# A change to a kernel

A Trainium2 kernel in raw Bass. Each change is traced through the code before it is run; then its result is given, and at the end why.

## The inputs

From the reference program:

~~~python
D_MODEL = 1024
BATCH = 1
SEQ = 256
DEPTH = 2
N_MIXERS = 2
N_MAMBA = (DEPTH + 1) // 2
N_MOBA = DEPTH // 2
SSM_EXPAND = 2
SSM_D_INNER = SSM_EXPAND * D_MODEL
SSM_HEAD_DIM = 64
SSM_HEADS = SSM_D_INNER // SSM_HEAD_DIM
SSM_GROUPS = 8
SSM_HEADS_PER_GROUP = SSM_HEADS // SSM_GROUPS
SSM_STATE = 128
SSM_CONV = 4
SSM_CHUNK = 256
SSM_CONV_DIM = SSM_D_INNER + 2 * SSM_GROUPS * SSM_STATE
SSM_IN_DIM = SSM_D_INNER + SSM_CONV_DIM + SSM_HEADS
ATTN_HEAD_DIM = 64
ATTN_HEADS = D_MODEL // ATTN_HEAD_DIM
MOBA_BLOCK = 256
MOBA_TOPK = 3
MOBA_Q_CHUNK = 16
ALIBI_MAX_BIAS = 8.0
D_FF = 2816
RMS_EPS = 1e-6
N_A_LAYERS = (DEPTH + 1) // 2
N_B_LAYERS = DEPTH // 2
Q_BLOCK = 128
SB_HEADS = 16
SB_HEAD_DIM = D_MODEL // SB_HEADS
DSA_HEADS = 16
DSA_LATENT = 128
DSA_V_DIM = D_MODEL // DSA_HEADS
IDX_HEADS = 8
IDX_DIM = 64
TOPK_MAX = 256
DSA_IN = DSA_HEADS * DSA_LATENT + DSA_LATENT + IDX_HEADS * IDX_DIM + IDX_DIM + IDX_HEADS
NUM_BUCKETS = 32
MAX_DISTANCE = 128
CONV_W = 3
def setup_inputs(seed=0):
    out = dict(first_inputs(seed))
    for name, value in second_inputs(seed + 1).items():
        if name != "x":
            out[name + "_2"] = value
    return out
def setup_inputs(seed=0):
    import zlib
    import numpy as np
    out = dict(_drawn_inputs(seed))
    spreads = {}
    factors = {'ssm_conv_b': 6.287,
     'ssm_d': 5.198,
     'ssm_norm_w': 3.286,
     'ada_b_2': 3.425,
     'norm_mix_2': 3.035,
     'norm_ffn_2': 2.69,
     'dsa_q_norm_2': 8.0,
     'dsa_k_norm_2': 8.0,
     'ffn_conv_b_2': 8.0}
    for name, (base, spread) in spreads.items():
        noise = np.random.default_rng([zlib.crc32(name.encode()), seed]).standard_normal(out[name].shape)
        drawn = base * np.exp(spread * noise) if base else spread * noise
        out[name] = __import__('jax').numpy.asarray(drawn.astype(out[name].dtype))
    for name, factor in factors.items():
        out[name] = (out[name] * factor).astype(out[name].dtype)
    return out
~~~

## The kernel

This version passes the check below. Parts that the changes do not touch are left out, as marked.

~~~python
from contextlib import ExitStack
import numpy as np
import concourse.bass as bass
from concourse import mybir
F32 = mybir.dt.float32
F32R = mybir.dt.float32r
BF16 = mybir.dt.bfloat16
ALU = mybir.AluOpType
ACT = mybir.ActivationFunctionType
AX = mybir.AxisListType
P = 128
T = 256
D = 1024
KT = D // P
DFF = 2816
HD = 64
NFB = DFF // 256
GATE_AT = 1
MODS_OF = {0: (1, 2), 2: (3, 4), 3: (5, 6), 5: (7, 8), 7: (9,)}
MODS_STEP = {"gate": 2, "up": 1, "down": 1}
AHEAD = 2
NRAW = 6
NW = 3
EPS = 1e-6
NEG = -1e30
GONE = -3e38
EXP_LN = "natural_log_exp_and_others"
SILU = "silu_and_others"
STAGES = ["ffn", "mamba", "ffn", "ffn", "moba", "ffn", "sb", "cffn", "dsa", "cffn"]
NJOB = len(STAGES)
RESCALED = 6
GROUP_HEADS = 4
GROUPS = {"ffn": NFB, "cffn": NFB, "mamba": 8, "moba": 4, "sb": 4, "dsa": 4}
NBLK = {"ffn": 3 * NFB, "cffn": 3 * NFB, "mamba": 32, "moba": 16, "sb": 16, "dsa": 15}
PARAM_COLS = [("c", NJOB * 8), ("g", NJOB * 8), ("gfin", 8), ("modb", NJOB * 24), ("wsmall", 8 * 40),
# ... lines 36 to 40 left out
def offsets(cols):
    at, out = 0, {}
# ... lines 43 to 46 left out
PARAMS, NPARAM = offsets(PARAM_COLS)
CONSTS, NCONST = offsets(CONST_COLS)
def constants():
# ... lines 50 to 53 left out
    def put(name, v):
        at, n = CONSTS[name]
# ... lines 56 to 76 left out
def mod_parts(st, n, step):
    jobs = MODS_OF.get(st, ())
    at = 4 * (n - (2 if st == 0 else 1)) + {"gate": 0, "up": 2, "down": 3}[step]
# ... lines 80 to 83 left out
class Plan:
    def __init__(self, stages):
        self.stages = stages
# ... lines 87 to 90 left out
        for st, kind in enumerate(stages):
# ... lines 92 to 96 left out
        for name in total:
            for st in range(len(stages)):
                self.base[name].setdefault(st, 0)
            self.base[name][len(stages)] = total[name]
        self.total = total
    def steps(self, st, kind):
        g = GROUPS[kind]
        out = {"fold": 4, "mods": 1, "modv": 1, "pair": 3, "xup": 8, "sq": 8, "ss": 1, "ln": 1, "rstd": 1,
               "t": 8, "hhi": 8, "hlo": 8, "zero": 1, "ahi": 0, "alo": 0}
        if st == RESCALED:
            out |= {"sq": 16, "ln": 2, "rstd": 2, "ms2": 4, "xfin": 8}
        if kind in ("ffn", "cffn"):
            out |= {"silu": g, "mul": g, "ahi": g, "alo": g}
# ... lines 110 to 116 stand in the diff
        if kind in ("moba", "sb", "dsa"):
            out |= {"sc": 4 * g, "qev": g, "lg": 4 * g, "ptp": 4 * g, "ptc": 4 * g, "pv": 2 * g,
                    "ahi": 2 * g, "alo": 2 * g}
        if kind in ("moba", "sb"):
            out |= {"kev": g, "vev": g}
        if kind in ("moba", "dsa"):
            out |= {"mx": 4 * g, "nm": 4 * g, "ex": 4 * g, "rc": 4 * g, "prs": 4 * g}
# ... lines 124 to 130 stand in the diff
class Steps:
    def __init__(self, eng, plan, sems):
        self.eng, self.plan, self.sems = eng, plan, sems
# ... lines 134 to 139 left out
    def inc(self, name, ins):
        ins.then_inc(self.sems[name], 1)
        self.plan.tally[name] = self.plan.tally.get(name, 0) + self.trips
        return ins
    def wait(self, name, st, i=0, a=0, b=0):
        v = self.plan.base[name][st] + b + 1
        v = i * a + v if a else v
        if isinstance(v, int) and v <= 0:
            return
        self.eng.wait_ge(self.sems[name], v)
    def block(self, st, i=0, a=0, b=0):
        return self.plan.first[st] + b + i * a
def build(nc, weights, mods, params, consts, xin, out, stages=None):
    stages = stages or STAGES
    plan = Plan(stages)
    NST = len(stages)
    with ExitStack() as ctx:
        def sb(name, shape, dt=F32):
            return ctx.enter_context(nc.sbuf_tensor(name, shape, dt))
        raw = [sb(f"raw{s}", [P, 2048]) for s in range(NRAW)]
# ... lines 160 to 165 stand in the diff
        work3 = work[:, :].rearrange("p (k t) -> p k t", k=KT)
# ... lines 167 to 176 stand in the diff
        ws_hi = sb("ws_hi", [P, 8 * 40], F32R)
        ws_lo = sb("ws_lo", [P, 8 * 40], F32R)
        small = sb("small", [P, 4])
        cact = sb("cact", [P, NJOB * 8])
        rstd = sb("rstd", [P, T])
# ... lines 182 to 193 left out
        bank = [ctx.enter_context(nc.psum_tensor(f"bank{n}", [P, 512], F32)) for n in range(8)]
# ... lines 195 to 198 left out
        sems = {n: sem(n) for n in list(plan.total) + ["blk", "whi", "wlo", "macc", "const", "cact", "xst", "mo", "go", "gmods"]}
# ... lines 200 to 212 left out
        def par_(name, at=0, n=None):
            o, w = PARAMS[name]
            return par[:, o + at:o + at + (w if n is None else n)]
        def con_(name, rows=P):
            o, w = CONSTS[name]
            return con[0:rows, o:o + w]
        ident_b, below_b, above_b = conb[:, 0:P], conb[:, P:2 * P], conb[:, 2 * P:3 * P]
        zero_b = conb[:, 3 * P:4 * P]
        eps_c, eps128_c, one_c = small[:, 0:1], small[:, 1:2], small[:, 2:3]
# ... lines 222 to 224 left out
        rstd2 = mix[:, 2048:2304]
# ... lines 226 to 235 left out
        sqt = view(4352, 2, T)
        dtt, nac, dv, de, dw, dl, dm = (mix[:, 5248 + 64 * n:5312 + 64 * n] for n in range(7))
# ... lines 238 to 243 stand in the diff
        VB = view(1536, 2, T)
        PT = view(2048, 2, 384)
        mxt, nmx, sums, rcp = (mix[:, 2816 + 8 * n:2824 + 8 * n] for n in range(4))
        S = work[:, 0:1536].rearrange("p (h c) -> p h c", h=4)
# ... lines 248 to 251 left out
        wi = view(1800, 2, 8)
# ... lines 253 to 264 left out
        def _(eng):
            k = Steps(eng, plan, sems)
            for n in range(KT):
                if n >= 4:
                    eng.wait_ge(sems["mo"], n - 3)
                eng.dma_start(first_mod[n % 4], mods[n][:, 0:2048]).then_inc(s_mo[n % 4], 16)
# ... lines 271 to 278 left out
            def load_mod(q):
                if q < 16 * (NST - 1):
                    if q < 4:
                        eng.wait_ge(sems["fold"], 4)
# ... lines 283 to 285 left out
                    eng.dma_start(modw[q % 4], mods[KT + q // 2][:, half * 1536:(half + 1) * 1536]).then_inc(s_modw[q % 4], 16)
# ... lines 287 to 298 left out
            for m in range(KT):
                eng.wait_ge(sems["xup"], plan.base["xup"][NST - 1] + m + 1)
# ... lines 301 to 303 left out
        def _(eng):
# ... lines 305 to 308 left out
            def start():
# ... lines 310 to 315 left out
                eng.activation(ws_hi[:, :], par_("wsmall"), ACT.Copy).then_inc(sems["const"], 1)
# ... lines 317 to 319 left out
            def gate_weights(rnd):
# ... lines 321 to 324 left out
                for n in range(4):
                    eng.dma_start(gatew[:, n, :], mods[4 * rnd + n][:, 2048:3072]).then_inc(s_gate, 16)
# ... lines 327 to 334 left out
            def rs(out_, in_, scale, eps, name, st, i=0, a=0, b=0):
                k.inc(name[0], eng.activation(out_, in_, ACT.Ln, bias=eps, scale=scale))
                k.wait(name[0], st, i, a, b)
                return k.inc(name[1], eng.activation(out_, out_, ACT.Exp, scale=-0.5))
            def norm(st):
                eng.preload_act_table_set(EXP_LN)
                final = st == RESCALED
                for m in range(KT):
                    if st:
                        k.wait("xup", st - 1, b=m)
                    elif m == 0:
                        eng.wait_ge(s_in, 16)
                    k.inc("sq", eng.activation(work3[:, m, :], x[:, m, :], ACT.Square))
                    if final:
                        k.inc("sq", eng.activation(sq2[:, m, :], x[:, m, :], ACT.Square, scale=par_("gfin", m, 1)))
                if st == 0:
                    start()
                k.wait("ss", st)
                rs(rstd[:, :], bank[6][:, 0:T], 1.0 / D, eps_c, ("ln", "rstd"), st)
                if final:
                    k.wait("ms2", st, b=1)
                    rs(rstd2, rstd2, 1.0 / D, eps_c, ("ln", "rstd"), st, b=1)
                for m in range(KT):
                    k.wait("t", st, b=m)
                    k.inc("hhi", eng.activation(h_hi[:, m, :], work3[:, m, :], ACT.Identity,
                                                bias=modv[:, st, m:m + 1]))
            def ffn(st):
# ... lines 362 to 371 left out
                def hi(i, a, b):
                    final = i == NFB - 1
# ... lines 374 to 387 left out
            def cffn(st):
# ... lines 389 to 409 left out
                def hi(i, a, b):
                    final = i == NFB - 1
# ... lines 412 to 428 left out
            def mamba(st):
                def timestep():
                    k.wait("dta", st, b=0)
                    k.inc("dtx", eng.activation(de, dv, ACT.Abs))
                    k.wait("dtx", st, b=0)
                    k.inc("dtx", eng.activation(de, de, ACT.Exp, scale=-1.0))
                    k.wait("dta", st, b=1)
# ... lines 436 to 456 left out
                def body(i, a, b):
# ... lines 458 to 467 left out
                    k.wait("tap", st, i, 6, 2)
# ... lines 469 to 472 left out
                    k.wait("tap", st, i, 6, 5)
# ... lines 474 to 500 left out
            def heads(st, kind):
# ... lines 502 to 555 left out
                def body(i, a, b, more):
# ... lines 557 to 569 left out
                    if kind == "dsa":
                        evac("qev2", Q[:, 2:4, :], bank[5])
                        k.wait("qev2", st, i, 1, 0)
# ... lines 573 to 630 left out
            def sparse_front(st):
# ... lines 632 to 636 left out
                k.wait("pre", st, b=0)
                k.inc("ksq", eng.activation(qsq[0][:, 0:T], latT, ACT.Square))
                k.wait("relv", st)
# ... lines 640 to 651 left out
                for h in range(8):
                    k.wait("ix", st, b=h)
                    if h >= 2:
                        k.wait("isc", st, b=h - 1)
                    k.inc("rel", eng.activation(R[:, h % 2, :], bank[4 + h % 2][:, 0:384], ACT.Relu))
                k.wait("ltp", st)
                k.inc("ltc", eng.activation(ltok, bank[7][:, 0:T].rearrange("p (a t) -> p a t", **two), ACT.Copy))
                eng.wait_ge(s_rel, 32)
            programs = {"ffn": ffn, "cffn": cffn, "mamba": mamba, "moba": lambda st: heads(st, "moba"),
                        "sb": lambda st: heads(st, "sb"), "dsa": lambda st: heads(st, "dsa")}
            for st, kind in enumerate(stages):
                norm(st)
                if kind in ("ffn", "cffn"):
                    eng.preload_act_table_set(SILU)
                programs[kind](st)
        @block.vector
        def _(eng):
            k = Steps(eng, plan, sems)
            eng.memset(eps_c, EPS)
            eng.memset(eps128_c, EPS * P)
            eng.memset(one_c, 1.0)
            eng.memset(zero_b, 0.0)
            def more_constants():
                eng.wait_ge(s_con, 16)
                eng.tensor_scalar(below_b, con_("tri"), 1.0, -NEG, ALU.subtract, ALU.mult).then_inc(sems["xst"], 1)
                eng.wait_ge(sems["const"], 1)
                eng.tensor_tensor(ws_lo[:, :], par_("wsmall"), ws_hi[:, :], ALU.subtract).then_inc(sems["xst"], 1)
# ... lines 679 to 685 left out
            def fold(j, n):
# ... lines 687 to 693 left out
                else:
                    k.wait("fold", j, b=n - 2)
                    k.inc("fold", eng.tensor_reduce(folded[j % 3][:, f],
                                                    flat.rearrange("p (b c) -> p b c", c=32), AX.X, ALU.add))
            def gather(st, n, step):
# ... lines 699 to 702 left out
                for q in mod_parts(st, n, step):
                    m, c = macc[:, 1536 * (q % 2):1536 * (q % 2 + 1)], cact[:, KT + q // 2:KT + q // 2 + 1]
                    eng.wait_ge(s_modw[q % 4], 16 * (q // 4) + 16)
                    if q % 16 < 2:
                        k.wait("fold", q // 16, b=q % 2)
# ... lines 708 to 713 left out
            def first_gate(rnd):
# ... lines 715 to 723 left out
                if rnd:
# ... lines 725 to 727 left out
                    eng.tensor_reduce(gfold, gtr.rearrange("p (b c) -> p b c", c=32), AX.X,
                                      ALU.add).then_inc(sems["go"], 1)
            def tiles(st, c0, c1, at):
                sums = bank[7][:, at:at + 4 * (c1 - c0)].rearrange("p (c j) -> p c j", j=4)
                for j in range(4):
                    r = slice(32 * j, 32 * j + 32)
                    ins = eng.tensor_tensor(modv[r, st, c0:c1], sums[r, :, j],
                                            par_("modb", 24 * st + c0, c1 - c0)[r, :], ALU.add)
                return ins
            def modulation(st):
                k.wait("mods", st)
                mv = modv[:, st, :]
                ins = tiles(st, 0, 24 if st else 16, 0)
                ins.then_inc(sems["xst"], 1)
                eng.wait_ge(sems["xst"], 2 + 2 * st + 1)
                if st and stages[st] == "ffn":
                    eng.tensor_scalar(mv[:, 16:24], mv[:, 16:24], 0.5, None, ALU.mult)
                eng.tensor_scalar(gs[:, st, :], mv[:, 8:16], 1.0, None, ALU.add).then_inc(sems["xst"], 1)
                eng.wait_ge(sems["xst"], 2 + 2 * st + 2)
                k.inc("modv", eng.tensor_tensor(gs[:, st, :], gs[:, st, :], par_("g", 8 * st, 8), ALU.mult))
            def norm(st):
                final = st == RESCALED
                k.wait("rstd", st)
                r = rstd[:, :]
                if final:
                    k.inc("ms2", eng.tensor_tensor(rstd2, rstd[:, :], rstd[:, :], ALU.mult))
                    k.wait("ms2", st)
                    k.inc("ms2", eng.tensor_tensor(rstd2, rstd2, bank[6][:, T:2 * T], ALU.mult))
                    k.inc("ms2", eng.tensor_tensor(gs[:, st, :], gs[:, st, :], par_("gfin"), ALU.mult))
                    k.wait("rstd", st, b=1)
                    k.wait("ms2", st, b=2)
                    r = rstd2
                    k.inc("ms2", eng.tensor_tensor(r, r, rstd[:, :], ALU.mult))
                    k.wait("ms2", st, b=3)
                k.wait("modv", st)
                for m in range(KT):
                    k.inc("t", eng.scalar_tensor_tensor(out=work3[:, m, :], in0=x[:, m, :],
                                                        scalar=gs[:, st, m:m + 1], in1=r,
                                                        op0=ALU.mult, op1=ALU.mult))
                for m in range(KT):
                    k.wait("hhi", st, b=m)
                    k.inc("hlo", eng.scalar_tensor_tensor(
                        out=h_lo[:, m, :], in0=work3[:, m, :], scalar=modv[:, st, m:m + 1],
                        in1=h_hi[:, m, :], op0=ALU.add, op1=ALU.subtract))
                if final:
                    for m in range(KT):
                        k.inc("xfin", eng.scalar_tensor_tensor(
                            out=x[:, m, :], in0=x[:, m, :], scalar=par_("gfin", m, 1), in1=rstd[:, :],
                            op0=ALU.mult, op1=ALU.mult))
                if st == 0:
                    split(0, b=-1)
            def residual(st):
                if st == 0:
                    eng.wait_ge(sems["gmods"], 1)
                    tiles(0, 16, 24, 96).then_inc(sems["go"], 1)
                    eng.wait_ge(sems["go"], KT + 3)
                    eng.tensor_scalar(modv[:, 0, 16:24], modv[:, 0, 16:24], 0.5, None,
                                      ALU.mult).then_inc(sems["go"], 1)
                    eng.wait_ge(sems["go"], KT + 4)
                token = stages[st] == "mamba"
                if token:
                    k.wait("rs2", st, b=1)
                for pair in range(4):
                    if pair == 2:
                        split(st, b=NBLK[stages[st]] - 1)
                    if pair < 3:
                        k.wait("pair", st, b=pair)
                    else:
                        eng.wait_ge(sems["blk"], plan.first[st] + NBLK[stages[st]])
                    two = (2 * pair, 2 * pair + 1)
                    if token:
                        for m in two:
                            k.inc("xr", eng.tensor_tensor(work3[:, m, :], acc(m), r2, ALU.mult))
                    for m in two:
                        if token:
                            k.wait("xr", st, b=m)
                        k.inc("xup", eng.scalar_tensor_tensor(
                            out=x[:, m, :], in0=work3[:, m, :] if token else acc(m),
                            scalar=modv[:, st, 16 + m:17 + m], in1=x[:, m, :], op0=ALU.mult, op1=ALU.add))
            def ffn(st):
# ... lines 808 to 816 left out
                def lo(i):
                    final = i == NFB - 1
# ... lines 819 to 836 left out
            def cffn(st):
# ... lines 838 to 840 left out
                def taps(i, up):
                    b, dst = bank[5 if up else 4], cu if up else cg
                    k.wait("cid", st, i, 2, up)
# ... lines 844 to 862 left out
                def lo(i):
                    final = i == NFB - 1
# ... lines 865 to 880 left out
            def mamba(st):
                two = dict(a=2)
# ... lines 883 to 888 stand in the diff
                        step[0] += 1
# ... lines 890 to 896 stand in the diff
                    k.wait("dtx", st, b=2)
                    dt_step(eng.tensor_scalar(dw, dw, 1.0, None, ALU.subtract))
                    dt_step(eng.tensor_scalar(dm, dw, 0.0, None, ALU.is_equal))
                    dt_step(eng.tensor_tensor(dw, dw, dm, ALU.add))
                    dt_step(eng.reciprocal(dw, dw))
                    dt_step(eng.tensor_tensor(dl, dl, dm, ALU.add))
                    dt_step(eng.tensor_tensor(dl, dl, dw, ALU.mult))
                    dt_step(eng.tensor_tensor(dl, dl, de, ALU.mult))
                    dt_step(eng.scalar_tensor_tensor(out=dtt, in0=dv, scalar=0.0, in1=dl, op0=ALU.max, op1=ALU.add))
                    k.wait("dtx", st, b=3)
# ... lines 907 to 911 left out
                def cum():
                    k.wait("acp", st)
                    k.inc("acv", eng.tensor_scalar(nac, bank[6][:, T:T + 64], -1.0, None, ALU.mult))
                    eng.tensor_copy(acg[:, 0:T], bank[6][0:64, 0:T])
                    k.inc("acv", eng.tensor_copy(acg[:, T:384], bank[6][0:64, P:T]))
                    k.wait("acv", st, b=1)
# ... lines 918 to 920 left out
                    k.inc("acv", eng.tensor_tensor(acT[lo, T:384], bank[6][lo, P:T], acg[lo, T:384], ALU.subtract))
                def taps(i, which, dst, b):
                    k.wait("cid", st, i, 2, which)
                    for n, tap in enumerate((2, 1, 0)):
                        lag = 3 - tap
                        if n:
                            k.wait("tap", st, i, 6, 3 * which + n - 1)
# ... lines 928 to 953 left out
                def y_squares(i):
                    k.wait("ysq", st, i, 1, -1)
                    k.wait("sq0", st)
# ... lines 957 to 965 left out
                def body(i, a, b):
                    more = i > 0
# ... lines 968 to 983 left out
                    else:
                        cum()
                        k.wait("acv", st, b=2)
# ... lines 987 to 1014 left out
            def heads(st, kind):
# ... lines 1016 to 1100 left out
                out_lo(n, 0)
                arg(n, 2)
                arg(n, 3)
# ... lines 1104 to 1116 stand in the diff
                                                     op0=ALU.mult, op1=ALU.mult))
                split(st, b=2)
                k.wait("wiv", st)
                for h in range(8):
                    k.wait("rel", st, b=h)
                    k.wait("isc", st, b=h)
                    for c0, c1, tt in ((0, 128, 0), (128, 384, 1)):
                        ins = eng.scalar_tensor_tensor(out=isc[:, c0:c1], in0=R[:, h % 2, c0:c1],
                                                       scalar=wi[:, tt, h:h + 1], in1=isc[:, c0:c1],
# ... lines 1126 to 1130 left out
                for r in range(8):
                    for tt, (c0, c1) in enumerate(((0, 128), (128, 384))):
                        if r:
                            k.wait("top", st, b=4 * r - 2 + tt)
                        k.inc("top", eng.max(v8[tt], (wk if r else isc)[:, c0:c1]))
                    for tt, (c0, c1) in enumerate(((0, 128), (128, 384))):
                        k.wait("top", st, b=4 * r + tt)
# ... lines 1138 to 1145 left out
            for n in range(KT):
# ... lines 1147 to 1149 left out
                else:
                    eng.wait_ge(sems["mo"], n)
                    ins = eng.scalar_tensor_tensor(out=macc[:, 0:2048], in0=first_mod[n % 4], scalar=cact[:, n:n + 1],
                                                   in1=macc[:, 0:2048], op0=ALU.mult, op1=ALU.add)
                ins.then_inc(sems["mo"], 1)
            for n in range(4):
                fold(0, n)
            more_constants()
            split(0, b=-2)
            modulation(0)
# ... lines 1160 to 1168 stand in the diff
            def begin(st, i, a, b):
                eng.wait_ge(sems["wlo"], k.block(st, i, a, b) + 1)
                s = k.block(st, 0 if a % NW == 0 else i, a, b) % NW
                return [w[s][:, :] for w in (w_hi, w_lo)]
            def three(dst, ah, al, bh, bl, start, stop, skip=False):
                eng.matmul(dst, ah, bh, start=start, stop=False, skip_group_check=skip)
                eng.matmul(dst, ah, bl, start=False, stop=False, skip_group_check=skip)
                return eng.matmul(dst, al, bh, start=False, stop=stop, skip_group_check=skip)
            def gemm(dst, st, i=0, a=0, b=0, tokens=False, first=False):
                hi, lo = [w.rearrange("p (k n) -> p k n", k=KT) for w in begin(st, i, a, b)]
                both = [(m, slice(m * P, (m + 1) * P), dst[:, m * T:(m + 1) * T]) for m in range(2)]
                if first:
                    for kk in range(KT):
                        k.wait("hhi", st, b=kk)
# ... lines 1183 to 1187 left out
                    for kk in range(KT):
                        k.wait("hlo", st, b=kk)
                        for m, part, d in both:
                            mm = eng.matmul(d, hi[:, kk, part], h_lo[:, kk, :], start=False, stop=kk == KT - 1,
                                            skip_group_check=True)
                else:
                    for m, part, d in both:
                        for kk in range(KT):
                            if tokens:
                                mm = three(d, h_hi[:, kk, part], h_lo[:, kk, part], hi[:, kk, :], lo[:, kk, :],
                                           kk == 0, kk == KT - 1)
                            else:
                                mm = three(d, hi[:, kk, part], lo[:, kk, part], h_hi[:, kk, :], h_lo[:, kk, :],
                                           kk == 0, kk == KT - 1)
                mm.then_inc(sems["blk"], 1)
            def gemm_out(st, i=0, a=0, b=0, ready=None):
                hi, lo = [w.rearrange("p (k n) -> p k n", k=2) for w in begin(st, i, a, b)]
                for kk in range(2):
                    ready(kk)
                    for m in range(KT):
                        part = slice(m * P, (m + 1) * P)
                        mm = three(acc(m), hi[:, kk, part], lo[:, kk, part], a_hi[:, kk, :], a_lo[:, kk, :],
                                   False, False, True)
                mm.then_inc(sems["blk"], 1)
            def modulation(st):
                k.wait("fold", st, b=3)
                if st:
                    k.wait("modv", st - 1)
                w = 96 if st else 64
                k.inc("mods", eng.matmul(bank[7][:, 0:w], con_("fold"), folded[st % 3][:, 0:w], start=True, stop=True))
            def squares(st, pair):
                final = st == RESCALED
                for m in (2 * pair, 2 * pair + 1):
                    for r in range(2 if final else 1):
                        k.wait("sq", st, b=(2 * m + r) if final else m)
                        mm = eng.matmul(bank[6][:, r * T:(r + 1) * T], con_("ones"), (sq2 if r else work3)[:, m, :],
# ... lines 1224 to 1226 left out
            def norm(st):
                if st == 0:
# ... lines 1229 to 1232 left out
                    eng.wait_ge(sems["xst"], 2)
                else:
                    k.wait("xup", st - 1, b=7)
                for n in range(4):
                    mm = eng.matmul(bank[n][:, :].rearrange("p (a c) -> p a c", a=4), ident_b,
                                    zero_b.unsqueeze(1).to_broadcast([P, 4, P]), start=True, stop=True)
                k.inc("zero", mm)
            def ffn(st):
# ... lines 1241 to 1250 left out
                def down(i, a, b):
                    gemm_out(st, i, a, b, lambda kk: k.wait("alo", st, i, 1, -1) if kk == 0 else None)
# ... lines 1253 to 1261 left out
                down(n, 3, 1)
                last(st, lambda: k.wait("alo", st, b=n))
            def last(st, ready):
                hi, lo = [w.rearrange("p (k n) -> p k n", k=2) for w in begin(st, 0, 0, NBLK[stages[st]] - 1)]
                ready()
                ffn = stages[st] in ("ffn", "cffn")
                ahi, alo = (z_hi, z_lo) if ffn else (a_hi, a_lo)
                more = st + 1 < NST
                if st == 0:
# ... lines 1271 to 1276 stand in the diff
                    for m in (2 * pair, 2 * pair + 1):
                        part = slice(m * P, (m + 1) * P)
                        for kk in range(2):
                            mm = three(acc(m), hi[:, kk, part], lo[:, kk, part], ahi[:, kk, :], alo[:, kk, :],
                                       False, False, True)
                    if pair < 3:
                        k.inc("pair", mm)
                    else:
# ... lines 1285 to 1302 stand in the diff
                    k.wait("dta", st, b=11)
                    d0, d1 = dta[:, 0, 0, :], dta[:, 1, 0, :]
# ... lines 1305 to 1307 left out
                    d0, d1 = (dta[:, tt, :, :].rearrange("p d h -> p (d h)") for tt in range(2))
                    eng.matmul(bank[6][0:64, 0:P], d0, tri, start=True, stop=True)
                    eng.matmul(bank[6][0:64, P:T], d0, ones, start=True, stop=False)
                    k.inc("acp", eng.matmul(bank[6][0:64, P:T], d1, tri, start=False, stop=True))
# ... lines 1312 to 1319 left out
                def parts(i):
                    k.wait("sil", st, i, 3, 0)
                    for m in range(2):
                        for tt in range(2):
                            mm = eng.transpose(bank[4][:, tt * T + m * P:tt * T + (m + 1) * P],
# ... lines 1325 to 1329 left out
                def first_rows(i):
                    if i == 0:
                        k.wait("acv", st, b=2)
# ... lines 1333 to 1338 left out
                def y_out(i):
                    k.wait("dec", st, i, 4, -2)
                    k.wait("xdt", st, i, 1, -1)
                    for h in range(4):
# ... lines 1343 to 1346 left out
                        mm = eng.matmul(bank[6][rows_, c0 + P:c0 + T], xdt[:, 1, ch], S[:, h, T:384],
                                        start=False, stop=True)
                    k.inc("yc", mm)
                def body(i, a, b):
                    more = i > 0
                    k.wait("xdt", st, i, 1, -1)
                    gemm(bank[4], st, i, a, b, first=not more)
                    if more:
                        more_rows(i)
                    else:
# ... lines 1357 to 1362 stand in the diff
                    gemm(bank[7], st, i, a, b + 2)
                    if not more:
                        cum()
                    parts(i)
                    if more:
                        gemm_out(st, i, a, b + 3, lambda kk: k.wait("alo", st, i, 1, -1) if kk == 0 else None)
# ... lines 1369 to 1380 left out
            def heads(st, kind):
                n = GROUPS[kind]
                def scores(i):
# ... lines 1384 to 1388 left out
                    k.wait("qev" if kind != "dsa" else "qev2", st, i, 1, 0)
                    if kind != "dsa":
                        k.wait("kev", st, i, 1, 0)
                    else:
                        k.wait(*free[7][:1], st, i, *free[7][1:])
                        for h in range(4):
                            if h % 2 == 0:
                                k.wait("qsq", st, i, 2, h // 2)
                            for tt in range(2):
                                q2 = qsq[h // 2][:, (h % 2) * T + tt * P:(h % 2) * T + (tt + 1) * P]
                                mm = eng.matmul(bank[7][:, 2 * h + tt:2 * h + tt + 1], q2, con_("ones")[:, 0:1],
                                                start=True, stop=True)
                        k.inc("qss", mm)
                    for h in range(4):
# ... lines 1403 to 1405 left out
                        if kind == "moba":
                            eng.matmul(b[:, 0:P], Q[r, m, 0:P], KB[r, m, 0:P], start=True, stop=True)
                            mm = eng.matmul(b[:, P:384], Q[r, m, P:T], KB[r, m, :], start=True, stop=True)
                        elif kind == "sb":
                            eng.matmul(b[:, 0:T], KB[r, m, 0:P], Q[r, m, :], start=True, stop=True)
                            mm = eng.matmul(b[:, T:384], KB[r, m, P:T], Q[r, m, P:T], start=True, stop=True)
                        else:
# ... lines 1413 to 1421 left out
                            mm = eng.matmul(b[:, 0:384], ident_b, maskb, start=False, stop=True,
                                            skip_group_check=True)
                        k.inc("sc", mm)
                def turn(i, h):
# ... lines 1426 to 1432 left out
                    if kind == "sb":
# ... lines 1434 to 1439 left out
                        mm = eng.matmul(diag, ident_b, above_b.unsqueeze(1).to_broadcast([P, 2, P]),
                                        start=False, stop=True, skip_group_check=True)
                    else:
                        for c in range(3):
                            mm = eng.transpose(b[:, c * P:(c + 1) * P], S[:, h, c * P:(c + 1) * P], con_("ident"))
                    k.inc("ptp", mm)
                def values(i, p):
# ... lines 1447 to 1452 left out
                    for h in (2 * p, 2 * p + 1):
# ... lines 1454 to 1461 left out
                        mm = eng.matmul(d[:, P:T], v[1], pr[:, T:384], start=False, stop=True)
                    k.inc("pv", mm)
                def lift(i, p):
# ... lines 1465 to 1468 left out
                    for j in range(2):
                        h = 2 * p + j
                        mm = eng.matmul(bank[5][HD * j:HD * j + HD, p * T:(p + 1) * T], wu[:, h * HD:(h + 1) * HD],
                                        OL[:, j, :], start=True, stop=True)
                    k.inc("olc", mm)
                def body(i, a, b, more):
# ... lines 1475 to 1486 left out
                    if kind == "dsa":
                        if more:
                            k.wait("qev2", st, i, 1, 0)
# ... lines 1490 to 1498 left out
                    if more:
                        gemm_out(st, i, a, b + (2 if kind == "dsa" else 3),
                                 lambda kk: k.wait("alo", st, i, 2, kk - 2))
# ... lines 1502 to 1521 left out
                k.wait("ptc", st, b=4 * n - 1)
                last(st, lambda: k.wait("alo", st, b=2 * n - 1))
# ... lines 1524 to 1541 stand in the diff
                k.wait("klr", st, b=1)
                for tt in range(2):
                    mm = eng.transpose(bank[7][:, tt * P:(tt + 1) * P], latT[:, tt * P:(tt + 1) * P], con_("ident"))
                k.inc("ltp", mm)
                k.wait("pre", st, b=2)
                for h in range(8):
                    if h >= 2:
                        k.wait("rel", st, b=h - 2)
# ... lines 1550 to 1552 left out
                k.wait("rel", st, b=7)
# ... lines 1554 to 1561 left out
def pack(inp):
# ... lines 1563 to 1577 left out
    def ffn(i, j):
        pipelined([wide(f["ffn_w_gate"][i, j]), wide(f["ffn_w_up"][i, j])], deep(f["ffn_w_down"][i, j]))
    def cffn(i):
# ... lines 1581 to 1606 left out
    mods = np.concatenate([f["mod_w"].reshape(6, D, 3 * D),
                           f["ada_w_2"].reshape(2, D, 2, 3 * D).transpose(0, 2, 1, 3).reshape(4, D, 3 * D)])
    mods = mods.reshape(NJOB * KT, P, 3 * D)
# ... lines 1610 to 1612 left out
    def put(name, v):
        at, n = PARAMS[name]
# ... lines 1615 to 1649 left out
~~~

## The check

Each version is built for the chip and then run in the instruction-level simulator with its race detector on. The run must end, and the outputs must be finite and agree with the reference within bounds. A version can fail by a data race, a semaphore race, a deadlock, NaN or inf, wrong values, a read of memory that it has not written, or a refusal by the build. The simulator fills memory that was never written with NaN and refuses most reads of bytes that still belong to an earlier tile.

## Change 1, to the kernel above

~~~diff
--- before.py
+++ after.py
@@ -110,7 +110,7 @@
         if kind == "cffn":
             out |= {"cid": 2 * g, "tap1": 2 * g, "tap2": 2 * g}
         if kind == "mamba":
-            out |= {"dtp": 1, "dta": 12, "dtx": 4, "acp": 1, "acv": 3, "sq0": 1, "cid": 2 * g, "tap": 6 * g,
+            out |= {"dtr": 1, "dtc": 1, "dtp": 1, "dta": 12, "dtx": 4, "acp": 1, "acv": 3, "sq0": 1, "cid": 2 * g, "tap": 6 * g,
                     "sil": 3 * g, "acg": g, "xt": g, "cb": g, "br": 4 * g, "xdt": g, "cbs": g, "dx": g,
                     "dec": 4 * g, "wv": 4 * g, "yc": g, "y1": g, "zw": g, "yz": g, "ysq": g, "yn": g, "yac": g,
                     "ahi": g, "alo": g, "rs2p": 1, "rs2": 2, "xr": 8}
@@ -124,7 +124,7 @@
         if kind == "sb":
             out |= {"ab": 4 * g, "ea": 4 * g, "la": 4 * g, "lk": 4 * g, "prb": 4 * g, "arg": 4 * g}
         if kind == "dsa":
-            out |= {"qev2": g, "pre": 3, "wip": 1, "relp": 1, "wiv": 1, "relv": 1, "ix": 8, "rel": 8,
+            out |= {"qev2": g, "pre": 3, "wir": 1, "wic": 1, "wip": 1, "relp": 1, "wiv": 1, "relv": 1, "ix": 8, "rel": 8,
                     "isc": 10, "top": 32, "msk": 2, "ksq": 1, "kss": 1, "klr": 2, "gkq": 1, "kn": 1,
                     "ltp": 1, "ltc": 1, "qsq": 2 * g, "qss": g, "qlr": 2 * g, "ol": 2 * g, "olc": 2 * g, "wu": g}
         return out
@@ -160,6 +160,9 @@
         w_hi = [sb(f"w_hi{s}", [P, 2048], F32R) for s in range(NW)]
         w_lo = [sb(f"w_lo{s}", [P, 2048], F32R) for s in range(NW)]
         x = sb("x", [P, KT, T])
+        folded3 = sb("folded3", [P, 3, 96])
+        folded = [folded3[:, n, :] for n in range(3)]
+        gs = sb("gs", [P, NJOB, 8])
         h_hi = sb("h_hi", [P, KT, T], F32R)
         h_lo = sb("h_lo", [P, KT, T], F32R)
         work = sb("work", [P, KT * T])
@@ -167,10 +170,7 @@
         modws = sb("modws", [P, 6144])
         modw = [modws[:, 1536 * s:1536 * (s + 1)] for s in range(4)]
         macc = sb("macc", [P, 3072])
-        folded3 = sb("folded3", [P, 3, 96])
-        folded = [folded3[:, n, :] for n in range(3)]
         modv = sb("modv", [P, NJOB, 24])
-        gs = sb("gs", [P, NJOB, 8])
         par = sb("par", [P, NPARAM])
         con = sb("con", [P, NCONST])
         conb = sb("conb", [P, 4 * P + 384], BF16)
@@ -238,6 +238,7 @@
         dta = mix[:, 5696:5824].rearrange("p (a d h) -> p a d h", a=2, d=2)
         ea = mix[:, 5824:5856]
         r2 = mix[:, 5856:6112]
+        dtrow, wirow = work[0:32, 1536:1792], work[0:8, 0:256]
         yn = work[:, 1536:2048].rearrange("p (a t) -> p a t", a=2)
         Q = view(0, 4, T)
         KB = view(1024, 2, T)
@@ -883,6 +884,8 @@
                 k.inc("sq0", eng.memset(sqa, 0.0))
                 step = [0]
                 def timestep():
+                    k.wait("dtr", st)
+                    k.inc("dtc", eng.tensor_copy(dtrow, bank[6][0:32, 0:T]))
                     k.wait("dtp", st)
                     def dt_step(ins, wait=True):
                         k.inc("dta", ins)
@@ -890,7 +893,7 @@
                         if wait:
                             k.wait("dta", st, b=step[0] - 1)
                     dt_step(eng.tensor_tensor(dv.rearrange("p (a h) -> p a h", a=2),
-                                              bank[6][:, 0:64].rearrange("p (a h) -> p a h", a=2),
+                                              bank[6][:, T:T + 64].rearrange("p (a h) -> p a h", a=2),
                                               par_("dtb").unsqueeze(1).to_broadcast([P, 2, 32]), ALU.add), False)
                     k.wait("dtx", st, b=1)
                     dt_step(eng.tensor_scalar(dw, de, 1.0, None, ALU.add))
@@ -1104,13 +1107,16 @@
                 out_lo(n, 1)
             def sparse_front(st):
                 split(st, b=0)
+                k.wait("wir", st)
+                k.inc("wic", eng.tensor_copy(wirow, bank[6][0:8, 0:T]))
                 k.wait("relp", st)
-                k.inc("wiv", eng.tensor_scalar(wi, bank[7][:, 0:16].rearrange("p (a h) -> p a h", a=2), 8 ** -0.5,
-                                               None, ALU.mult))
                 k.inc("relv", eng.tensor_copy(relS, bank[7][0:16, P:512]))
                 k.inc("gkq", eng.tensor_tensor(gkq, par_("qn"), par_("kn"), ALU.mult))
                 k.inc("isc", eng.memset(isc, 0.0))
                 split(st, b=1)
+                k.wait("wip", st)
+                k.inc("wiv", eng.tensor_scalar(wi, bank[6][:, T:T + 16].rearrange("p (a h) -> p a h", a=2), 8 ** -0.5,
+                                               None, ALU.mult))
                 k.wait("gkq", st)
                 k.wait("klr", st, b=1)
                 k.inc("kn", eng.scalar_tensor_tensor(out=kn, in0=latT, scalar=gkq, in1=rstd[:, :],
@@ -1160,9 +1166,9 @@
             for st, kind in enumerate(stages):
                 norm(st)
                 programs[kind](st)
-                residual(st)
                 if st + 1 < NST:
                     modulation(st + 1)
+                residual(st)
         @block.tensor
         def _(eng):
             k = Steps(eng, plan, sems)
@@ -1271,6 +1277,8 @@
                     eng.wait_ge(sems["go"], KT + 2)
                     eng.matmul(bank[7][:, 96:128], con_("fold"), gfold, start=True,
                                stop=True).then_inc(sems["gmods"], 1)
+                if more:
+                    modulation(st + 1)
                 for pair in range(4):
                     if pair == 3 and more:
                         squares(st + 1, 0)
@@ -1285,18 +1293,21 @@
                         mm.then_inc(sems["blk"], 1)
                 if more:
                     squares(st + 1, 1)
-                    modulation(st + 1)
                     squares(st + 1, 2)
                     squares(st + 1, 3)
             def mamba(st):
                 def timestep():
                     k.wait("rstd", st)
+                    for kk in range(KT):
+                        ws = slice(40 * kk, 40 * kk + 32)
+                        mm = three(bank[6][0:32, 0:T], ws_hi[:, ws], ws_lo[:, ws], h_hi[:, kk, :], h_lo[:, kk, :],
+                                   kk == 0, kk == KT - 1)
+                    k.inc("dtr", mm)
+                def timestep_columns():
+                    k.wait("dtc", st)
                     for tt in range(2):
-                        for kk in range(KT):
-                            part = slice(tt * P, (tt + 1) * P)
-                            ws = slice(40 * kk, 40 * kk + 32)
-                            mm = three(bank[6][:, 32 * tt:32 * tt + 32], h_hi[:, kk, part], h_lo[:, kk, part],
-                                       ws_hi[:, ws], ws_lo[:, ws], kk == 0, kk == KT - 1)
+                        mm = eng.transpose(bank[6][:, T + 32 * tt:T + 32 * tt + 32], dtrow[:, tt * P:(tt + 1) * P],
+                                           con_("ident")[0:32, 0:32])
                     k.inc("dtp", mm)
                 tri, ones = con_("tri"), con_("ones")
                 def cum():
@@ -1357,6 +1368,8 @@
                         timestep()
                     k.wait("cbs", st, i, 1, -1)
                     gemm(bank[5], st, i, a, b + 1)
+                    if not more:
+                        timestep_columns()
                     if more:
                         y_out(i)
                         k.wait("dec", st, i, 4, -1)
@@ -1524,18 +1537,23 @@
             def sparse_front(st):
                 gemm(bank[4], st, b=0, first=True)
                 k.wait("modv", st)
-                for tt in range(2):
-                    for kk in range(KT):
-                        part, ws = slice(tt * P, (tt + 1) * P), slice(40 * kk + 32, 40 * kk + 40)
-                        mm = three(bank[7][:, 8 * tt:8 * tt + 8], h_hi[:, kk, part], h_lo[:, kk, part],
-                                   ws_hi[:, ws], ws_lo[:, ws], kk == 0, kk == KT - 1)
-                k.inc("wip", mm)
+                for kk in range(KT):
+                    ws = slice(40 * kk + 32, 40 * kk + 40)
+                    mm = three(bank[6][0:8, 0:T], ws_hi[:, ws], ws_lo[:, ws], h_hi[:, kk, :], h_lo[:, kk, :],
+                               kk == 0, kk == KT - 1)
+                k.inc("wir", mm)
                 o, _ = PARAMS["relb"]
                 k.inc("relp", eng.matmul(bank[7][0:16, P:512], par[0:32, o:o + 16], con_("onehot", 32),
                                          start=True, stop=True))
                 for n in (1, 2):
                     gemm(bank[4 + n], st, b=n)
                     if n == 1:
+                        k.wait("wic", st)
+                        for tt in range(2):
+                            mm = eng.transpose(bank[6][:, T + 8 * tt:T + 8 * tt + 8], wirow[:, tt * P:(tt + 1) * P],
+                                               con_("ident")[0:8, 0:8])
+                        k.inc("wip", mm)
+                        k.wait("wiv", st)
                         k.wait("relv", st)
                         k.wait("ksq", st)
                         k.inc("kss", eng.matmul(bank[7][:, 0:T], con_("ones"), qsq[0][:, 0:T], start=True, stop=True))
~~~

### Trace

Step 1. The hunks in order.
- Plan: mamba gains "dtr" and "dtc" (1 each), dsa gains "wir" and "wic" (1 each). All four become semaphores through `list(plan.total)`.
- Allocation: `folded3` and `gs` move before `h_hi`. Shapes are unchanged.
- Views: `dtrow = work[0:32, 1536:1792]`, `wirow = work[0:8, 0:256]`.
- Vector mamba `timestep`: waits dtr, copies bank 6 rows 0:32 to `dtrow`, increments dtc. The bias add now reads bank 6 columns 256:320.
- Vector `sparse_front`: a wic copy is added, and wiv moves after `split(st, b=1)` and reads bank 6 columns 256:272.
- Vector main loop: `modulation(st + 1)` now precedes `residual(st)`.
- PE `last`: `modulation(st + 1)` moves before the pair loop, out of the place after `squares(st + 1, 1)`.
- PE mamba: the products come out as rows, and `timestep_columns` follows `gemm(bank[5])`.
- PE `sparse_front`: wi rows in bank 6, transposes after gemm n=1, then a wait on wiv.

Step 2. Counters. dtr and wir each have one PE increment, dtc and wic one vector increment, each in one stage, which matches the plan. The printed plan has roughly a hundred names, and "blk" and its companions add ten. The Trainium skill's overview gives 256 semaphores per core, of which some are reserved, and four more likely fit. The moved allocations keep the same bytes.

Step 3. Can the modulation swap close a cycle? PE in `last(0)` waits go KT+2, issues the gmods matmul, then `k.wait("fold", 1, b=3)` and `k.wait("modv", 0)`. For st=0, `at = 4*(n-2)+...` gives 4 parts per n, so n=2..9 cover the 32 parts of jobs 1 and 2, inside vector `ffn(0)` and before both moved calls. Middle trip: `last(2)` needs job 3, which `MODS_OF[2]` covers. `last(5)` needs job 6, made in stage 3. `last(8)` needs job 9, made in stage 7. Every fold comes from code before `residual`.
PE's own begin in `last` needs block NBLK-1. The initial calls `split(0, b=-2)` and `split(0, b=-1)` indicate that split b prepares block b+2, so NBLK-1 comes from b=NBLK-3, before residual. The split inside residual serves the next stage. Apart from its own xst increments, vector in `modulation(st+1)` waits only mods, which PE issues before any wait on xup. No cycle.

Step 4. Does xst still count right? After more_constants it is 2, and modulation(0) takes it to 3 and 4. modulation(1) waits 2+2*1+1 = 5 and then 6. Residual uses "go", waiting KT+3 and KT+4 after its own increments. The swap mixes no count.

Step 5. Bank 7 at stage 0. gmods writes columns 96:128, then mods writes 0:96 with start=True. Per the Trainium skill's PSUM page the start clears bits, not data, so 96:128 keeps its values. Could vector read 96:128 while PE still writes 0:96? Vector waits `k.wait("mods", st)` in modulation before it reaches gmods, and matmuls complete in order. After that PE writes the accumulators and bank 6. The modv and gs rows written are st+1, while residual reads row st.

Step 6. Bank 7 in other stages before the mods matmul. `ready()` runs first. In ffn and cffn it waits for the last alo, downstream of the activation and product of the last group. In heads the ptc wait and the last alo precede it. In mamba, rs2p is produced and read by the rs2 chain in lines left out. Formerly `squares(st+1, 0)` waited on sq, hence on xup, hence on rs2, before modulation. That protection is gone from mods. If rs2p lay in bank 7, ScalarE's read would be unordered with mods. The bank is not printed, so this remains a risk and not a finding.

Step 7. mamba rows. The stationary is ws [128,32], the moving operand h [128,256], the output [32,256] fp32 in bank 6: legal, one bank. `k.wait("rstd", st)` orders the write after the Ln read of bank 6. `three(...)` keeps hi·hi, lo·hi and hi·lo, with roles swapped: ah=ws_hi, bl=h_lo, al=ws_lo. The product set is the same.
Who still uses work 1536:1792, that is work3[:,6,:]? ScalarE hhi and vector hlo read it. PE's first gemm waits `k.wait("hlo", st, b=kk)` up to 7 and every hhi, so dtr follows both. The copy is safe. yn later overwrites those bytes, but vector has by then waited for dtp in `timestep`, hence for the finished transposes.

Step 8. mamba columns. The input is [32,128], the identity [32,32], the output [128,32] at 256 and 288, all fp32. The add reads 256:320 as (a h) with a=tt, matching. Vector has finished reading bank 6 before PE passes `k.wait("dtc", st)`. Next, PE writes bank 6 again in `cum` after `k.wait("dta", st, b=11)`, so the read at 256:320 is over.
Is there a hang between dtr and dtp? PE meets the cbs wait with i=0, b=-1, which is base and already met. `gemm(bank[5])` needs block first+1, split in residual(0) at pair 2. Neither needs the vector past its dtp wait. Both paths proceed.

Step 9. dsa rows. The first gemm has waited all hhi, so t, rstd and the Ln read of bank 6 are past, and wir may write bank 6. wirow takes work3[:,0,:], whose hhi and hlo readers are done by the first gemm's waits. Transposes put [128,8] at 256 and 264, and wiv reads 256:272 as (a h). `gemm(bank[6], b=2)` follows `k.wait("wiv", st)`, so no reader remains. relp in bank 7 is still behind the modv wait.
Are wirow's bytes overwritten before the transposes? The isc memset and ScalarE's ksq come in that window. The bases of isc and qsq are left out. S is the printed tenant of work 0:1536 and is filled after the front.

Step 10. dsa cycle question. PE's kss waits wiv, and wiv is after vector `split(st, b=1)`. That split needs slot first%3, freed by the already issued first gemm, and ScalarE's hi half. If ScalarE issued that hi half after waiting kss, the three would lock. ScalarE's printed lines run ksq, then the relv wait, then lines 640 to 651 left out. relv and wic precede the vector's split(1), so the printed part progresses. The place of the hi split is unseen.

Step 11. Weighing. No printed line yields a fault. The riskiest new access is the early mods write to bank 7, closed in ffn, cffn and heads by `ready()` on alo and for vector by `k.wait("mods", st)`. Three unseen points stay open: rs2p's bank, the homes of isc and qsq, and ScalarE's split order in the dsa front, where a hang would be the likeliest failure. The forecast is a pass.

Verdict before the run: it passes the check (chance of passing: 72 in 100).

### Result

The version passed the check.

## Why change 1 passed

A near version failed with a data race:

~~~text
PsumBankConflict: PSUM bank conflict (core 0): DVE READ(bank7) and the earlier PE WRITE(bank7) both use PSUM bank 7, partitions 0-31, and nothing orders them: the earlier instruction is PE instruction #1551 and engine DVE is only synchronized with PE instructions through #1550.
Prior Instruction I-7392 :  PE Matmult wait:S[s_go]>=10 out=[dt.float32@bank7_set+96:[[512, 128], [1, 32]]] in=[dt.float32@gfold_set:[[32, 128], [1, 32]], dt.float32@con_set+1436:[[1948, 128], [1, 128]]] start_tensor_calc=True stop_tensor_calc=True tile_size=(128, 128) tile_position=(0, 0)  update:S[s_gmods]++1
[cut]
~~~

From that version to this one (the hunks that bear on the fault; 8 others are left out):

~~~diff
--- before.py
+++ after.py
@@ -1275,6 +1271,4 @@
                 hi, lo = [w.rearrange("p (k n) -> p k n", k=2) for w in begin(st, 0, 0, NBLK[stages[st]] - 1)]
                 ready()
-                if st + 1 < NST:
-                    modulation(st + 1)
                 ffn = stages[st] in ("ffn", "cffn")
                 ahi, alo = (z_hi, z_lo) if ffn else (a_hi, a_lo)
@@ -1284,4 +1278,6 @@
                     eng.matmul(bank[7][:, 96:128], con_("fold"), gfold, start=True,
                                stop=True).then_inc(sems["gmods"], 1)
+                if more:
+                    modulation(st + 1)
                 for pair in range(4):
                     if pair == 3 and more:
~~~

The easiest place to break is bank 7 in PE `last(0)`. Two matmuls write it: `bank[7][:, 96:128]` (increments `gmods`) and the mods product in `bank[7][:, 0:w]`. Vector now runs `modulation(1)` before `residual(0)`, so its first reads of bank 7 wait only on `mods`.

In the near version PE called `modulation(st + 1)` right after `ready()`, ahead of the gmods matmul. The message's I-7392 writes `bank7_set+96`, waits `s_go>=10` (KT+2) and updates `s_gmods`. DVE was synchronized only through PE #1550, likely the mods matmul, and not through #1551, which wrote the bank. The reader is likely the 0-31 slice of `tiles(st, 0, 24 if st else 16, 0)`.

In this version `if more: modulation(st + 1)` stands after the gmods matmul. MATMULs complete in program order (skill page), so the `mods` wait covers both writes. PE then leaves bank 7 alone for the rest of `last(0)`. The later read of 96:128 in `residual(0)` also has its own `gmods` wait.

The deciding rule, in the message and the PSUM page alike, is that two engines on one bank and quadrant need an order, even on disjoint columns. In the kernel before change 1, `squares(st + 1, 1)` stood between the two matmuls and waited, through `sq` and `xup`, on `residual(0)`.

On a chip. No chip run of this version is shown, and a pass in the simulator leaves that open.

The trace in hindsight. The forecast was right. Step 5 decided it: gmods first, mods second, vector held by `k.wait("mods", st)`, matmuls completing in order. It asked only about a read of 96:128 against the 0:96 write; the pair that failed nearby is a DVE read of bank 7, likely 0:96, against the 96:128 write. The same facts close it, but step 11 names only the early mods write as riskiest.

Steps 6, 9 and 10 rested on left-out lines: the bank of rs2p, the homes of isc and qsq, and ScalarE's split order. The pass settles these for the simulator: no race was reported and no hang occurred. Step 3's reading of what each split prepares was inferred from the calls and agrees with the printed calls.

To carry over. When a reader engine is moved ahead of another wait, list every PE write to that PSUM bank and quadrant around the new place, disjoint columns included, and check that by then it has waited, directly or through another engine that waited, for an increment on the last of them before the read in PE order, or on a later matmul or drain of PE, and that PE writes behind the read are ordered after it.
